# A change to a kernel

A Trainium2 kernel in raw Bass. Each change is traced through the code before it is run; then its result is given, and at the end why.

## The inputs

From the reference program:

~~~python
D_MODEL = 1024
BATCH = 1
SEQ = 256
DEPTH = 2
HEAD_DIM = 64
A_WIDTH = D_MODEL // 2
A_HEADS = A_WIDTH // HEAD_DIM
CHUNK = 128
B_WIDTH = D_MODEL // 2
CONV_WIDTH = 31
IN_WIDTH = 2 * A_WIDTH + 2 * B_WIDTH
ATTN_HEADS = D_MODEL // HEAD_DIM
DILATED_PATTERNS = ((128, 1), (512, 4), (2048, 16))
BLOCK = 128
ROPE_THETA = 10000.0
D_FF = 2816
FFN_CONV_WIDTH = 3
EPS = 1e-6
NEG = -1e30
DEPTH_2 = 1
N_BRANCH = 3
BRANCH_WIDTH = 512
SSM_HEADS = 8
SSM_HEAD_DIM = 64
SSM_INNER = 512
SSM_GROUPS = 2
SSM_STATE = 128
SSM_CONV = 4
SSD_CHUNK = 128
SSM_XBC = SSM_INNER + 2 * SSM_GROUPS * SSM_STATE
SB_HEADS = 4
SB_HEAD_DIM = 128
SB_INNER = 512
SB_BLOCK = 128
GDN_HEADS = 4
GDN_HEAD_DIM = 128
GDN_INNER = 512
GDN_CONV = 4
GDN_CHUNK = 64
MOE_GROUPS = 4
EXPERTS_PER_GROUP = 8
N_EXPERTS = 32
MOE_TOP_K = 2
EXPERT_FF = 512
MOE_BLOCK = 128
IN_SPLITS = (SSM_INNER, SSM_XBC, SSM_HEADS, 3 * SB_INNER, 3 * GDN_INNER, GDN_HEADS, GDN_HEADS, GDN_INNER, N_BRANCH * D_MODEL)
def setup_inputs(seed=0):
    out = dict(first_inputs(seed))
    for name, value in second_inputs(seed + 1).items():
        if name != "x":
            out[name + "_2"] = value
    return out
def setup_inputs(seed=0):
    import zlib
    import numpy as np
    out = dict(_drawn_inputs(seed))
    spreads = {}
    factors = {'even_b_in': 2.859,
     'even_v_ln_g': 6.631,
     'even_v_ln_b': 7.511,
     'even_b_s': 4.526,
     'even_conv_ln_g': 4.176,
     'even_conv_ln_b': 5.17,
     'odd_norm_g': 6.122,
     'ffn_norm_g': 2.906,
     'ffn_conv_b': 2.672,
     'norm_mix_2': 7.35,
     'norm_ffn_2': 6.083,
     'ssm_conv_b_2': 32.589,
     'ssm_d_2': 64.0,
     'ssm_norm_2': 29.573,
     'sb_q_norm_2': 8.0,
     'sb_k_norm_2': 8.0,
     'gdn_norm_2': 8.0,
     'b_group_2': 64.0,
     'b_router_2': 8.0}
    for name, (base, spread) in spreads.items():
        noise = np.random.default_rng([zlib.crc32(name.encode()), seed]).standard_normal(out[name].shape)
        drawn = base * np.exp(spread * noise) if base else spread * noise
        out[name] = jnp.asarray(drawn.astype(out[name].dtype))
    for name, factor in factors.items():
        out[name] = (out[name] * factor).astype(out[name].dtype)
    return out
~~~

## The kernel

This version passes the check below. Parts that the changes do not touch are left out, as marked.

~~~python
from contextlib import ExitStack
import numpy as np
import concourse.bass as bass
from concourse import mybir
F32 = mybir.dt.float32
F32R = mybir.dt.float32r
I32 = mybir.dt.int32
ALU = mybir.AluOpType
ACT = mybir.ActivationFunctionType
AX = mybir.AxisListType.X
ds = bass.ds
P = 128
T = 256
NT = T // P
D = 1024
KD = D // P
HALF = 512
KH = HALF // P
CONV = 31
FF = 2816
KF = FF // P
HEADS = 16
HD = 64
EPS = 1e-6
NEG = -1e30
RING = 4
ADA = 24
ARING = 3
E = 32
EG = 4
SLOTS = 64
# ... lines 32 to 45 left out
POOL_SLOT = 3
# ... lines 47 to 50 left out
def col_layout():
# ... lines 52 to 56 left out
    at, out = 0, {}
# ... lines 58 to 61 left out
def const_arrays():
# ... lines 63 to 74 left out
    def pattern_bias(q0, k0):
        q = q0 + np.arange(P)[:, None]
        k = k0 + np.arange(P)[None, :]
        n = np.zeros((P, P))
        for dil in (1, 4, 16):
# ... lines 80 to 86 stand in the diff
        "bias00": pattern_bias(0, 0), "bias10": pattern_bias(P, 0), "bias11": pattern_bias(P, P),
        "neg_causal": np.where(j <= t, 0.0, NEG),
        "upto64": (j <= t) & same, "ones64": same, "neg_causal64": np.where((j <= t) & same, 0.0, NEG),
        "before64": (j < t) & same,
        "iota": np.tile(np.arange(P) % SLOTS, (P, 1)), "iota_e": np.tile(np.arange(E), (P, 1)),
# ... lines 92 to 102 left out
class Seen:
    def __init__(self):
        self.n = {}
    def __call__(self, sem, k=1):
        self.n[sem.name] = self.n.get(sem.name, 0) + k
        return self.now(sem)
    def now(self, sem):
        return self.n.get(sem.name, 0)
class Arena:
    def __init__(self, tensor, size):
        self.t, self.at, self.size = tensor, 0, size
    def take(self, n):
        self.at += n
        assert self.at <= self.size, self.at
        return self.t[:, self.at - n:self.at]
def program(nc, A, out):
# ... lines 119 to 121 left out
    with ctx:
        def sb(name, shape, dt=F32):
            return ctx.enter_context(nc.sbuf_tensor(name, shape, dt))
        def sem(name):
            return ctx.enter_context(nc.semaphore(name))
        x = sb("x", [P, KD, T])
        h = sb("h", [P, KD, T])
        sq = sb("sq", [P, KD, T])
        rs = sb("rs", [P, 4, T])
        cat = sb("cat", [P, KD, T])
        ring = sb("ring", [P, RING, D])
        colp = sb("colp", [P, ncols])
        nconst = sum(v.shape[1] for v in consts.values())
# ... lines 135 to 141 stand in the diff
        flag_i = sb("flag_i", [P, 1], I32)[:, :]
        ARENA = 33008
        K, at = {}, 0
        for name, v in consts.items():
            K[name] = cst[:, at:at + v.shape[1]]
            at += v.shape[1]
        def col(name, i=0, n=1):
            a = cols[name][0] + i
            return colp[:, a:a + n]
        with ExitStack() as first_block:
            def sb1(name, shape, dt=F32, stack=first_block):
                return stack.enter_context(nc.sbuf_tensor(name, shape, dt))
            aring = sb1("aring", [P, ARING, 2 * D])
            w_hi, w_lo = sb1("w_hi", [P, RING, D], F32R), sb1("w_lo", [P, RING, D], F32R)
            r_hi, r_lo = sb1("r_hi", [P, KD, T], F32R), sb1("r_lo", [P, KD, T], F32R)
# ... lines 157 to 169 left out
        lin = [ctx.enter_context(nc.psum_tensor(f"lin{b}", [P, 512], F32)) for b in range(4)]
        stat = ctx.enter_context(nc.psum_tensor("stat", [P, 4, T], F32))
# ... lines 172 to 175 left out
        panel_done = sem("panel_done")
# ... lines 177 to 181 left out
        bank_free = [sem(f"bank_free{b}") for b in range(4)]
        sq_ready = sem("sq_ready")
        sums_ready = sem("sums_ready")
        ln_done = sem("ln_done")
        rs_ready = sem("rs_ready")
        mean_ready = sem("mean_ready")
        centred = sem("centred")
        h_ready = sem("h_ready")
        h_whole = sem("h_whole")
        r_hi_ready = sem("r_hi_ready")
# ... lines 192 to 220 left out
        modrow_ready = sem("modrow_ready")
        mod_turned = sem("mod_turned")
        mod_read = sem("mod_read")
        stored = sem("stored")
        events = {}
        def ev(name):
            if name not in events:
                events[name] = sem(name)
            return events[name]
# ... lines 230 to 255 left out
        S2.at = mark
# ... lines 257 to 279 left out
        class Panels:
            def __init__(self, eng):
                self.eng, self.n, self.free = eng, 0, [0] * 4
            def done(self, j=0, it=None, per=RING):
                self.eng.wait_ge(panel_done, self.n + j + 1 if it is None else it * per + (self.n + j + 1))
                return (self.n + j) % RING
            def taken(self, j, it=None, per=1):
                b = (self.n + j) % RING
                v = self.free[b] + j // RING + 1
                self.eng.wait_ge(bank_free[b], v if it is None else it * per + v)
            def advance(self, k):
                for _ in range(k):
                    self.free[self.n % RING] += 1
                    self.n += 1
            def advance_down(self):
                self.n += KF
                self.free = [f + 1 for f in self.free]
            def settled(self):
                for b in range(4):
                    self.eng.wait_ge(bank_free[b], self.free[b])
# ... lines 300 to 311 left out
        vt0 = a.take(NT * HALF).rearrange("p (c f) -> p c f", c=NT)
        ws0 = a.take(8 * P).rearrange("p (h t) -> p h t", h=8)
        wsm0 = a.take(8 * P).rearrange("p (h t) -> p h t", h=8)
        bs0 = a.take(4 * P).rearrange("p (j t) -> p j t", j=4)
        a = Arena(mixers_t, MIXERS)
# ... lines 317 to 322 stand in the diff
        s1 = a.take(4 * SC).rearrange("p (b s) -> p b s", b=4)
        p1 = a.take(4 * SC).rearrange("p (b s) -> p b s", b=4)
        pt1 = a.take(4 * SC).rearrange("p (b s) -> p b s", b=4)
        mx1 = a.take(2 * HEADS)
        l1 = a.take(2 * HEADS)
# ... lines 328 to 338 left out
        def _(sp):
# ... lines 340 to 342 left out
            def load_panel(j=None, it=None, per=RING):
# ... lines 344 to 347 left out
                elif it is not None:
                    sp.wait_ge(panel_done, it * per + (n - RING + 1))
                elif n >= RING:
                    sp.wait_ge(panel_done, n - RING + 1)
# ... lines 352 to 358 left out
            def load_panels(count):
                for _ in range(count):
                    load_panel()
            def load_loop(count):
                with sp.Fori(0, count // RING) as it:
                    for j in range(RING):
# ... lines 365 to 371 stand in the diff
                for a in range(n_ada[0], n_ada[0] + count):
                    if a >= ARING:
# ... lines 374 to 378 left out
            sp.dma_start(cst[:, early:], A["consts"][:, early:]).then_inc(extra_loaded, 16)
            sp.dma_start(rows[:, :], A["rows"].partition_broadcast(P)).then_inc(extra_loaded, 16)
# ... lines 381 to 441 left out
        def _(pe):
# ... lines 443 to 449 left out
            def bank(b, it=None, per=1, later=0):
                v = panels.free[b] + later
                if it is not None:
                    pe.wait_ge(bank_free[b], it * per + v)
                elif v:
                    pe.wait_ge(bank_free[b], v)
            def split_panel(j=0, it=None):
                n = panels.n + j
                wait_split(pe, n, it)
                return n % RING
            def split_matmul(o, w, r, start, stop):
                slot, c = w
                pe.matmul(o, w_hi[:, slot, c], r[0], start=start, stop=False, skip_group_check=True)
                pe.matmul(o, w_hi[:, slot, c], r[1], start=False, stop=False, skip_group_check=True)
                return pe.matmul(o, w_lo[:, slot, c], r[0], start=False, stop=stop, skip_group_check=True)
            def split_linear(b, first=False):
                for i in range(KD):
                    if first:
                        pe.wait_ge(h_ready, seen(h_ready))
                    mm = split_matmul(lin[b][:, 0:T], (b, slice(i * P, (i + 1) * P)), (r_hi[:, i, :], r_lo[:, i, :]),
                                      i == 0, i == KD - 1)
                mm.then_inc(panel_done, 1)
            def product(b, rhs, k=KD, first=False):
                w = ring[:, b, 0:k * P].rearrange("p (k n) -> p k n", k=k)
                for i in range(k):
                    if first:
                        pe.wait_ge(h_ready, seen(h_ready))
                    mm = pe.matmul(lin[b][:, 0:T], w[:, i, :], rhs[:, i, :], start=i == 0, stop=i == k - 1)
                mm.then_inc(panel_done, 1)
            def linear(rhs, count, k=KD, first=False):
                for m in range(count):
                    b = split_panel() if rhs is None else panel()
                    bank(b)
                    if rhs is None:
                        split_linear(b, first and m == 0)
                    else:
                        product(b, rhs, k, first and m == 0)
                    panels.advance(1)
            def stream_sum(tiles, into=0):
                if tiles[0] == 0 and seen.now(ln_done):
                    pe.wait_ge(ln_done, seen.now(ln_done))
                pe.wait_ge(sq_ready, seen(sq_ready))
                for m in tiles:
                    mm = pe.matmul(stat[:, 0, :], K["ones"], sq[:, m, :], start=m == 0, stop=m == KD - 1,
                                   skip_group_check=True)
# ... lines 495 to 500 stand in the diff
                    if m >= 2:
                        stream_sum([m - 2])
                for m in (KD - 2, KD - 1):
                    stream_sum([m])
            def sums(src, groups, k):
                pe.wait_ge(sq_ready, seen(sq_ready))
                if seen.now(ln_done):
                    pe.wait_ge(ln_done, seen.now(ln_done))
# ... lines 509 to 512 left out
                mm.then_inc(sums_ready, 1)
                seen(ln_done)
            def mean(src, dst):
# ... lines 516 to 530 stand in the diff
                        bank(b, it)
                        split_linear(b)
# ... lines 533 to 540 stand in the diff
                        mm = split_matmul(downbank(m // 2)[:, (m % 2) * T:(m % 2 + 1) * T], (b, slice(m * P, (m + 1) * P)),
                                          parts, first and m % 2 == 0, last)
                    mm.then_inc(panel_done, 1)
                for k in (0, 1):
                    pe.wait_ge(act_tile, base + k + 1)
                    down(split_panel(k), slice(k, k + 1), k == 0, False)
                with pe.Fori(0, 4) as it:
# ... lines 548 to 557 stand in the diff
                pe.wait_ge(act_tile, base + KF)
                ends = [(split_panel(k), [t[:, k, :] for t in (hid_hi, hid_lo)]) for k in (KF - 2, KF - 1)]
                for pair in range(4):
                    for n, (b, parts) in enumerate(ends):
# ... lines 562 to 564 left out
                        if pair == 3:
                            mm.then_inc(panel_done, 1)
                        elif n == 1:
# ... lines 568 to 577 stand in the diff
                    pe.wait_ge(ada_loaded[a % ARING], 16 * (a // ARING + 1))
                    for q in range(4):
                        mm = pe.matmul(bank[32 * q:32 * q + 32, :], c_act[:, k:k + 1].to_broadcast([P, 32]),
# ... lines 581 to 583 left out
            def modulation_columns(bank, chunk):
                pe.wait_ge(modrow_ready, chunk + 1)
                for i in range(4):
                    mm = pe.matmul(bank[:, 4 * i:4 * i + 4], modrow[:, chunk % 2, i * P:(i + 1) * P], K["ident"][:, 0:P:32],
                                   start=True, stop=True, skip_group_check=True)
                mm.then_inc(mod_turned, 1)
# ... lines 590 to 601 left out
            for b in range(4):
                pe.wait_ge(bank_free[b], v_taken[b])
# ... lines 604 to 627 left out
            modulation(statbank(1), 6, 2)
            pe.wait_ge(ya_ready, 1)
            modulation(mixbank(1), 8, 3)
# ... lines 631 to 649 stand in the diff
            panels.settled()
            for g in range(4):
                if g >= 2:
# ... lines 653 to 659 left out
            for i in range(HEADS + 3):
# ... lines 661 to 678 left out
                if i >= 3:
# ... lines 680 to 683 left out
                    o = lin[(g // 2) % 2][64 * (g % 2):64 * (g % 2) + 64, :]
                    v = [vt1[:, c, g * HD:(g + 1) * HD] for c in range(NT)]
                    pe.matmul(o[:, 0:P], v[0], pt1[:, g % 4, 0:P], start=True, stop=True, skip_group_check=True)
                    pe.matmul(o[:, P:T], v[0], pt1[:, g % 4, P:2 * P], start=True, stop=False, skip_group_check=True)
# ... lines 688 to 700 stand in the diff
                for i in range(KD):
                    if c == 0:
                        pe.wait_ge(h_ready, seen(h_ready))
# ... lines 704 to 902 left out
            branch_panels(2, 8, 12)
            pe.wait_ge(ev("yb2_done"), 1)
# ... lines 905 to 911 stand in the diff
                        pe.wait_ge(h_ready, seen(h_ready))
                    mm = pe.matmul(mixbank(0)[:, c * 36:(c + 1) * 36], h[:, i, c * P:(c + 1) * P], wsmall[:, i, 16:52],
# ... lines 914 to 1003 left out
        def _(act):
            seen = Seen()
            panels = Panels(act)
            def norm(src, tiles, groups=1, width=D):
                act.activation(sq[:, 0:tiles, :], src, ACT.Square).then_inc(sq_ready, 1)
                norm_rest(groups, width)
            next_split = [OUT0]
            def split_hi(upto):
                for n in range(next_split[0], upto):
                    next_split[0] = n + 1
                    if is_split(n):
                        act.wait_ge(panel_loaded[n % RING], 16 * (n // RING + 1))
                        act.wait_ge(panel_done, n - RING + 1)
                        act.activation(w_hi[:, n % RING, :], ring[:, n % RING, :], ACT.Copy).then_inc(w_hi_ready, 1)
            def split_hi_loop(n, it):
                act.wait_ge(panel_loaded[n % RING], it * 16 + 16 * (n // RING + 1))
                act.wait_ge(panel_done, it * RING + (n - RING + 1))
                act.activation(w_hi[:, n % RING, :], ring[:, n % RING, :], ACT.Copy).then_inc(w_hi_ready, 1)
            def round_rows():
# ... lines 1023 to 1047 stand in the diff
                    .then_inc(ln_done, 1)
                act.wait_ge(ln_done, seen(ln_done))
                act.activation(rs[:, at:at + groups, :], rs[:, at:at + groups, :], ACT.Exp, scale=-0.5).then_inc(rs_ready, 1)
            def take(dst, func=ACT.Copy, **kw):
                b = panels.done()
                act.activation(dst, lin[b][:, 0:T], func, **kw).then_inc(bank_free[b], 1)
                panels.advance(1)
                if panels.n > OUT0:
                    split_hi(panels.n + RING)
            def tap0(dst, b, w, bias):
                act.activation(dst, lin[b][:, 0:T], ACT.Identity, bias=bias, scale=w).then_inc(tap0_done, 1)
            def ffn(l, first=None):
                if first is not None:
                    first()
                w2 = cols["ffn_cw"][0] + (l * 3 + 2) * 2 * KF
                cb = cols["ffn_cb"][0] + l * 2 * KF
                act.activation(sgf[:, 0, 0:1], K["one"], ACT.Silu)
                with act.Fori(0, KF // 2) as it:
                    for j in range(4):
                        if j % 2 == 0:
                            act.wait_ge(act_tile, it * 2 + (1 + l * KF + j // 2))
                        b = panels.done(j, it)
                        tile = j // 2 + KF * (j % 2)
                        tap0(ub[:, j, :], b, colp[:, ds(it * 2 + (w2 + tile), 1)], colp[:, ds(it * 2 + (cb + tile), 1)])
                        if j % 2 == 1:
                            panels.taken(j - 1, it)
                            act.activation(sgf[:, j // 2, :], ub[:, j - 1, :], ACT.Silu).then_inc(silu_done, 1)
                        split_hi_loop(panels.n + j + RING, it)
                panels.advance(2 * KF)
                for n in range(4, 6):
                    split_hi_loop(panels.n + n, 0)
                with act.Fori(0, 4) as it:
                    for j in range(4):
                        split_hi_loop(panels.n + 6 + j, it)
                next_split[0] = panels.n + KF
                split_hi(min(panels.n + KF + 2, BLOCK2))
# ... lines 1084 to 1093 left out
            def modulation_row(bank, chunk):
                act.wait_ge(ada_done, 8 * (chunk + 1))
                if chunk == 2:
                    act.wait_ge(mod_turned, 1)
                act.activation(modrow[:, chunk % 2, :], bank, ACT.Copy).then_inc(modrow_ready, 1)
            def squares(k, n):
                act.wait_ge(centred, n)
                act.activation(sq[:, k:k + KH, :], (xc0, sg0)[n - 1], ACT.Square).then_inc(sq_ready, 1)
# ... lines 1102 to 1108 left out
            for j in range(KH):
                act.wait_ge(v_scaled, j + 1)
                act.activation(v0[:, j, :], v0[:, j, :], ACT.Identity, bias=col("vln_b", j)).then_inc(v_normed, 1)
# ... lines 1112 to 1115 left out
            act.activation(r_hi[:, 0:KH, :], cat[:, 0:KH, :], ACT.Copy).then_inc(yb_ready, 1)
            act.wait_ge(yb_normed, 1)
            for j in range(KH):
                act.activation(cat[:, KH + j, :], cv0[:, j, :], ACT.Silu, bias=col("cln_b", j)).then_inc(act_step, 1)
                act.wait_ge(act_step, seen(act_step))
                act.activation(r_hi[:, KH + j, :], cat[:, KH + j, :], ACT.Copy).then_inc(yb_ready, 1)
# ... lines 1122 to 1134 stand in the diff
                    if i >= 4:
                        act.wait_ge(pt_ready, i - 3)
                    for c, (a0, a1) in enumerate(((0, P), (P, 3 * P))):
                        ins = act.activation(p1[:, i % 4, a0:a1], s1[:, i % 4, a0:a1], ACT.Exp,
                                             bias=mx1[:, 2 * i + c:2 * i + c + 1], accum_out=l1[:, 2 * i + c:2 * i + c + 1])
                    ins.then_inc(exp_ready, 1)
                if i >= 2:
# ... lines 1142 to 1145 left out
                    act.activation(pt1[:, g % 4, :], statbank(g)[:, 0:SC], ACT.Copy).then_inc(pt_copied, 1)
# ... lines 1147 to 1155 left out
            def conv_tiles(dst, count, w, bias, done):
                for n in range(count + 1):
                    if n < count:
                        tap0(dst[:, n, :], panels.done(n), w(n), bias(n))
                    if n:
                        panels.taken(n - 1)
# ... lines 1162 to 1172 stand in the diff
                    act.activation(h[:, k, :], h[:, k, :], ACT.Identity, bias=mod[:, 3 * half * KD + k:3 * half * KD + k + 1])\
                        .then_inc(h_ready, 1)
            shifted(0)
# ... lines 1176 to 1181 left out
            act.activation(spl, spe, ACT.Ln, bias=K["one"]).then_inc(ev("small_act"), 1)
# ... lines 1183 to 1186 left out
            act.activation(eg, cums[:, :, 8:12], ACT.Exp).then_inc(ev("decays_ready"), 1)
# ... lines 1188 to 1190 left out
            def gates(i, first, last):
                if i != BRANCHES[0] and first == 0:
                    act.wait_ge(gated, 8 * BRANCHES.index(i))
                for j in range(first, last):
                    if j % 3:
                        b = panels.done()
                        act.activation(gates8[:, 2 * (j // 3) + j % 3 - 1, :], lin[b][:, 0:T], ACT.Tanh, scale=0.5)\
                            .then_inc(bank_free[b], 1)
                    panels.advance(1)
            take(sq_kv[:, 0, :])
            for k, ps in ((0, mixp), (1, stat)):
                act.wait_ge(ev("m_rows_ready"), k + 1)
                act.activation(m_er[:, 4 * k:4 * k + 4, :], ps[:, :, P:T], ACT.Exp).then_inc(ev("m_rows_exp"), 1)
# ... lines 1204 to 1287 left out
        def _(pool):
# ... lines 1289 to 1292 left out
            first = OUT0 + RING + (POOL_SLOT - OUT0) % RING
            with pool.Fori(0, (BLOCK2 - first + RING - 1) // RING) as it:
                pool.wait_ge(w_hi_ready, it * RING + (splits_before(first) + 1))
                pool.tensor_tensor(w_lo[:, POOL_SLOT, :], ring[:, POOL_SLOT, :], w_hi[:, POOL_SLOT, :].bitcast(F32),
                                   ALU.subtract).then_inc(w_split_pool, 1)
        @block.vector
        def _(dve):
            seen = Seen()
            panels = Panels(dve)
            def link(ins):
                ins.then_inc(dve_step, 1)
                dve.wait_ge(dve_step, seen(dve_step))
            next_split = [OUT0]
            def split_lo(upto):
                for n in range(next_split[0], upto):
                    next_split[0] = n + 1
                    if is_split(n):
                        split_lo_loop(n)
# ... lines 1311 to 1317 left out
            def split_stream(gain):
                dve.wait_ge(rs_ready, seen(rs_ready))
                for k in range(KD + 2):
                    if k < KD:
                        dve.scalar_tensor_tensor(h[:, k, :], x[:, k, :], gain(k), rs[:, 0, :], ALU.mult, ALU.mult)\
                            .then_inc(h_whole, 1)
                    if k >= 2:
# ... lines 1325 to 1330 stand in the diff
            def scale_stream(gain, event):
                dve.wait_ge(rs_ready, seen(rs_ready))
                for k in range(KD):
                    dve.scalar_tensor_tensor(h[:, k, :], x[:, k, :], gain(k), rs[:, 0, :], ALU.mult, ALU.mult).then_inc(event, 1)
            def residual(count, gate=None):
                for m in range(count):
# ... lines 1337 to 1341 left out
                    ins.then_inc(bank_free[b], 1)
# ... lines 1343 to 1345 left out
            def ffn(l):
# ... lines 1347 to 1349 left out
                first = cols["ffn_cw"][0] + l * 3 * 2 * KF
# ... lines 1351 to 1361 left out
                with dve.Fori(0, KF // 2) as it:
                    step = base
                    for j in range(4):
# ... lines 1365 to 1367 left out
                        dve.scalar_tensor_tensor(ub[:, j, 1:T], lin[b][:, 0:T - 1], colp[:, ds(it * 2 + (tile + 2 * KF), 1)],
                                                 ub[:, j, 1:T], ALU.mult, ALU.add).then_inc(dve_step, 1)
# ... lines 1370 to 1376 left out
                        dve.scalar_tensor_tensor(ub[:, j, 2:T], lin[b][:, 0:T - 2], colp[:, ds(it * 2 + tile, 1)],
                                                 ub[:, j, 2:T], ALU.mult, ALU.add).then_inc(bank_free[b], 1)
# ... lines 1379 to 1395 left out
                next_split[0] = panels.n + KF
                split_lo(min(panels.n + KF + 2, BLOCK2))
# ... lines 1398 to 1403 stand in the diff
                    else:
# ... lines 1405 to 1410 stand in the diff
                out, bias = (ap.rearrange("p (j i) -> p i j", j=4) for ap in (mod[:, 16 * chunk:16 * chunk + 16],
                                                                            col("b_ada", 16 * chunk, 16)))
                dve.tensor_tensor(out, bank[:, 0:16].rearrange("p (i j) -> p i j", i=4), bias, ALU.add).then_inc(mod_read, 1)
            for half in range(2):
                dve.memset(hc0[:, 2 * half:2 * half + 2, 0:PADC], 0.0).then_inc(act_tile, 1)
# ... lines 1416 to 1418 left out
            taps, last = [0] * KH, [0] * KH
            def gate_tile(j):
                panels.taken(0)
                b = panels.done(1)
                dve.scalar_tensor_tensor(hc0[:, j, PADC:], lin[b][:, 0:T], col("b_in", 8 + j), sg0[:, j, :], ALU.add, ALU.mult)\
                    .then_inc(bank_free[b], 1)
                panels.advance(2)
                dve.wait_ge(bank_free[b], panels.free[b])
            def convolve(tiles, rounds):
                for _ in range(rounds):
                    for j in tiles:
# ... lines 1430 to 1432 left out
                        else:
                            dve.wait_ge(conv_step, last[j])
# ... lines 1435 to 1437 left out
            def centre(dst, src, mean, n):
                dve.wait_ge(mean_ready, n)
                dve.tensor_tensor(dst, src, mean.unsqueeze(1).broadcast_to([P, KH, T]), ALU.subtract).then_inc(centred, 1)
# ... lines 1441 to 1457 left out
            dve.wait_ge(rs_ready, seen(rs_ready))
# ... lines 1459 to 1473 left out
            dve.wait_ge(rs_ready, seen(rs_ready))
# ... lines 1475 to 1477 left out
            for j in range(1 + KH):
                tiles = slice(0, KH) if j == 0 else slice(KH + j - 1, KH + j)
                dve.wait_ge(yb_ready, j + 1)
                dve.tensor_tensor(r_lo[:, tiles, :], cat[:, tiles, :], r_hi[:, tiles, :].bitcast(F32), ALU.subtract)\
# ... lines 1482 to 1501 stand in the diff
            a0 = list(K).index("bias00")
            bias_at = sum(v.shape[1] for v in list(consts.values())[:a0])
            bias = cst[:, bias_at:bias_at + SC]
            for i in range(HEADS + 3):
# ... lines 1506 to 1523 left out
                if i >= 4 and i % 2 == 0:
                    j = (i - 4) // 2
                    dve.wait_ge(o_ready, 2 * j + 2)
                    split_rows(j, lin[j % 2][:, 0:T]).then_inc(o_copied, 1)
# ... lines 1528 to 1548 stand in the diff
                    dve.wait_ge(tap0_done, convs[0] + n + 1)
                    for s in range(1, taps):
                        ins = dve.scalar_tensor_tensor(dst[:, n, s:T], lin[b][:, 0:T - s], tap_w(taps - 1 - s, n),
                                                       dst[:, n, s:T], ALU.mult, ALU.add)
                        if s < taps - 1:
                            link(ins)
                        else:
# ... lines 1556 to 1562 stand in the diff
            link(dve.tensor_tensor(spin, sm[:, :, 0:12], rows[:, a0:a0 + 12].unsqueeze(1).broadcast_to([P, NT, 12]), ALU.add))
            dve.tensor_copy(beta_in, sm[:, :, 12:16]).then_inc(ev("small_in"), 1)
            dve.wait_ge(ev("small_act"), 1)
            link(dve.scalar_tensor_tensor(spl, spin, 0.0, spl, ALU.max, ALU.add))
# ... lines 1567 to 1575 left out
            dve.tensor_tensor(gdif, cums[:, :, 12:16], cums[:, :, 8:12], ALU.subtract).then_inc(ev("cums_copied"), 1)
# ... lines 1577 to 1688 left out
            link(dve.tensor_tensor(flat(g_dt), masks("ident"), flat(g_dt), ALU.subtract))
# ... lines 1690 to 1692 left out
            dve.tensor_tensor(flat(g_d), masks("ident"), flat(g_d), ALU.subtract).then_inc(ev("g_d_ready"), 1)
# ... lines 1694 to 1742 left out
            dve.wait_ge(rs_ready, seen(rs_ready))
            dve.scalar_tensor_tensor(sq_kv[:, 0:4, :], sq_kv[:, 0:4, :], qn, rs[:, :, :], ALU.mult, ALU.mult).then_inc(ev("b_normed"), 1)
            dve.wait_ge(rs_ready, seen(rs_ready))
# ... lines 1746 to 1770 left out
            dve.tensor_copy(ybr[:, 4:8, :], stat[:, :, :]).then_inc(ev("yb2_done"), 1)
            gate_branch(2, 2)
            gate_branch(2, 3)
            for pair in range(4):
# ... lines 1775 to 1781 stand in the diff
            dve.memset(rankp, -1.0)
            dve.memset(wp, 0.0)
# ... lines 1784 to 1805 left out
            dve.tensor_tensor(r_ge, groups, wide(r_best, EG), ALU.subtract).then_inc(ev("route_in"), 1)
# ... lines 1807 to 1881 left out
def kernel(**inputs):
# ... lines 1883 to 1886 left out
    def tiles(v):
# ... lines 1888 to 1901 left out
    def ffn(l):
        up = columns(g["ffn_w_up"][l]).reshape(2, KF, P, D).transpose(1, 0, 2, 3).reshape(2 * KF, P, D)
        return [up, g["ffn_w_down"][l].reshape(KF, P, D)]
# ... lines 1905 to 1910 left out
    for first, end in ((XBC0, DT0), (Z0, XBC0), (GQ0, GAB0), (SB0, GQ0), (GG0, BR0)):
# ... lines 1912 to 1917 left out
    panels = _np.ascontiguousarray(_np.concatenate(stream, axis=0))
# ... lines 1919 to 1922 left out
    layout, _ = col_layout()
# ... lines 1924 to 1944 left out
~~~

## The check

Each version is built for the chip and then run in the instruction-level simulator with its race detector on. The run must end, and the outputs must be finite and agree with the reference within bounds. A version can fail by a data race, a semaphore race, a deadlock, NaN or inf, wrong values, a read of memory that it has not written, or a refusal by the build. The simulator fills memory that was never written with NaN and refuses most reads of bytes that still belong to an earlier tile.

## Change 1, to the kernel above

~~~diff
--- before.py
+++ after.py
@@ -80,7 +80,7 @@
             n += (k <= q) & ((q - k) % dil == 0) & ((q - k) // dil <= P)
         return np.where(n > 0, np.log(np.maximum(n, 1)), NEG)
     out = {
-        "eps": np.full((P, 1), EPS), "one": np.ones((P, 1)), "ones": np.ones((P, P)),
+        "eps": np.full((P, 1), EPS), "eps_sq": np.full((P, 1), EPS * EPS), "one": np.ones((P, 1)), "ones": np.ones((P, P)),
         "ident": j == t, "mean512": np.full((P, P), 1.0 / HALF),
         "upto": j <= t, "before": j < t, "after": j > t,
         "cos": np.cos(ang), "sin": np.sin(ang), "swap": swap,
@@ -135,7 +135,7 @@
         cst = sb("cst", [P, nconst])
         rows = sb("rows", [P, NROWS])
         mod = sb("mod", [P, 48])
-        gains = sb("gains", [P, 2 * KD])
+        gains = sb("gains", [P, 4 * KD])
         modrow = sb("modrow", [P, 2, 512])
         c_act = sb("c_act", [P, KD])
         wsmall = sb("wsmall", [P, KD, 52])
@@ -317,6 +317,7 @@
         qk1 = a.take(16 * T).rearrange("p (k t) -> p k t", k=16)
         qs1 = a.take(2 * T).rearrange("p (k t) -> p k t", k=2)
         rc1 = a.take(2 * T).rearrange("p (k t) -> p k t", k=2)
+        cos1, sin1 = a.take(T), a.take(T)
         v1 = a.take(8 * T).rearrange("p (k t) -> p k t", k=8)
         vt1 = a.take(NT * D).rearrange("p (c f) -> p c f", c=NT)
         SC = 3 * P
@@ -365,7 +366,7 @@
                         load_panel(j, it)
                 n_panels[0] += count
             sp.dma_start(x[:, :, :], A["x"]).then_inc(consts_loaded, 16)
-            early = 2 + P
+            early = 3 + P
             sp.dma_start(cst[:, 0:early], A["consts"][:, 0:early]).then_inc(consts_loaded, 16)
             sp.dma_start(colp[:, :], A["cols"]).then_inc(consts_loaded, 16)
             def load_ada(count):
@@ -495,6 +496,28 @@
                 if m == KD - 1:
                     mm.then_inc(sums_ready, 1)
                     seen(ln_done)
+            def weighted_sum(tiles):
+                for m in tiles:
+                    mm = pe.matmul(stat[:, 1, :], gains[:, 2 * KD + m:2 * KD + m + 1].to_broadcast([P, P]), sq[:, m, :],
+                                   start=False, stop=m == KD - 1, skip_group_check=True)
+                if m == KD - 1:
+                    mm.then_inc(sums_ready, 1)
+            def keep_warm(b, count):
+                pe.wait_ge(bank_free[b], panels.free[b])
+                for _ in range(count):
+                    pe.matmul(lin[b][:, :], K["ident"], cst[:, 0:512], start=True, stop=True, skip_group_check=True)
+            def opening_panel():
+                b = split_panel()
+                bank(b)
+                for i in range(KD):
+                    if i == KD - 2:
+                        stream_sum([4, 5])
+                        stream_sum([6, 7])
+                    pe.wait_ge(h_ready, seen(h_ready))
+                    mm = split_matmul(lin[b][:, 0:T], (b, slice(i * P, (i + 1) * P)), (r_hi[:, i, :], r_lo[:, i, :]),
+                                      i == 0, i == KD - 1)
+                mm.then_inc(panel_done, 1)
+                panels.advance(1)
             def project(rhs):
                 for m in range(KD):
                     linear(rhs, 1)
@@ -516,15 +539,21 @@
                 for i in range(KH):
                     mm = pe.matmul(dst, K["mean512"], src[:, i, :], start=i == 0, stop=i == KH - 1)
                 mm.then_inc(mean_ready, 1)
-            def keep_warm(b, count):
-                pe.wait_ge(bank_free[b], panels.free[b])
-                for _ in range(count):
-                    pe.matmul(lin[b][:, :], K["ident"], cst[:, 0:512], start=True, stop=True, skip_group_check=True)
-            def ffn(modulated=False):
-                for j in range(4):
+            def ffn(chunks, last):
+                opening = [split_panel(j) for j in (0, 1)]
+                for b in opening:
+                    bank(b)
+                for i in range(KD):
+                    pe.wait_ge(h_ready, seen(h_ready))
+                    for b in opening:
+                        mm = split_matmul(lin[b][:, 0:T], (b, slice(i * P, (i + 1) * P)), (r_hi[:, i, :], r_lo[:, i, :]),
+                                          i == 0, i == KD - 1)
+                        if i == KD - 1:
+                            mm.then_inc(panel_done, 1)
+                for j in (2, 3):
                     b = split_panel(j)
                     bank(b)
-                    split_linear(b, first=j == 0)
+                    split_linear(b)
                 with pe.Fori(1, KF // 2) as it:
                     for j in range(4):
                         b = split_panel(j, it)
@@ -533,8 +562,7 @@
                 panels.advance(2 * KF)
                 base = seen.now(act_tile)
                 seen(act_tile, KF)
-                if modulated:
-                    pe.wait_ge(modrow_ready, 2)
+                pe.wait_ge(modrow_ready, chunks[-1] + 1)
                 def down(b, k, first, last):
                     parts = [t[:, k, :].rearrange("p k t -> p (k t)") for t in (hid_hi, hid_lo)]
                     for m in range(KD):
@@ -548,10 +576,9 @@
                     for j in range(4):
                         pe.wait_ge(act_tile, it * 4 + (base + j + 3))
                         down(split_panel(j + 2, it), ds(it * 4 + (j + 2), 1), False, False)
-                if modulated:
-                    for chunk in range(2):
-                        pe.wait_ge(bank_free[chunk], panels.free[chunk])
-                        modulation_columns(lin[chunk], chunk)
+                for chunk in chunks:
+                    pe.wait_ge(bank_free[chunk], panels.free[chunk])
+                    modulation_columns(lin[chunk], chunk)
                 for k in range(18, KF - 2):
                     pe.wait_ge(act_tile, base + k + 1)
                     down(split_panel(k), slice(k, k + 1), False, False)
@@ -568,10 +595,13 @@
                             mm.then_inc(down_ready, 1)
                     if pair >= 2:
                         stream_sum([2 * pair - 4, 2 * pair - 3])
+                        if last:
+                            weighted_sum([2 * pair - 4, 2 * pair - 3])
                 panels.advance_down()
-                for b in (2, 3):
-                    stream_sum([2 * b, 2 * b + 1])
-                keep_warm(2, 4)
+                if last:
+                    for b in (2, 3):
+                        stream_sum([2 * b, 2 * b + 1])
+                        weighted_sum([2 * b, 2 * b + 1])
             def modulation(bank, first, count):
                 for a in range(first, first + count):
                     k = a % KD
@@ -631,19 +661,21 @@
             pe.wait_ge(r_split, 1 + KH)
             project(None)
             modulation(mixbank(1), 11, 5)
-            ffn(True)
+            ffn((0, 1), False)
             def swap_halves(n):
                 b = (qk_first + n) % 4
                 pe.wait_ge(bank_free[b], panels.free[b])
                 if n >= 2:
                     pe.wait_ge(qk_ready, n - 1)
+                else:
+                    pe.wait_ge(ln_done, seen.now(ln_done))
                 pe.matmul(stat[:, 2 * (n % 2), :], K["swap"], qs1[:, n % 2, :], start=True, stop=True)\
                     .then_inc(rot_ready, 1)
             qk_first = panels.n
-            for n in range(16):
-                linear(None, 1, first=n == 0)
-                if n:
-                    swap_halves(n - 1)
+            opening_panel()
+            for n in range(1, 16):
+                linear(None, 1)
+                swap_halves(n - 1)
             linear(None, 1)
             swap_halves(15)
             linear(None, 7)
@@ -688,13 +720,10 @@
                     pe.matmul(o[:, P:T], v[1], pt1[:, g % 4, 2 * P:3 * P], start=False, stop=True, skip_group_check=True)\
                         .then_inc(o_ready, 1)
             pe.wait_ge(o_copied, 8)
-            modulation_columns(lin[2], 2)
-            pe.wait_ge(mod_read, 3)
+            pe.wait_ge(modrow_ready, 3)
             project(None)
             keep_warm(panels.n % 4, 4)
-            ffn()
-            for m in range(KD):
-                stream_sum([m])
+            ffn((2,), True)
             keep_warm(2, 3)
             pe.wait_ge(extra_loaded, 80)
             for c in range(NT):
@@ -905,7 +934,6 @@
             branch_panels(1, 0, 12)
             panels.settled()
             project(merged)
-            keep_warm(panels.n % 4, 4)
             for c in range(NT):
                 for i in range(KD):
                     if c == 0:
@@ -1023,25 +1051,40 @@
                 for k in range(KD):
                     act.wait_ge(h_whole, seen(h_whole))
                     act.activation(r_hi[:, k, :], h[:, k, :], ACT.Copy).then_inc(r_hi_ready, 1)
-            def stream_norm(first=False, down=False, rows=True):
-                for m in range(0, KD, 2 if down else 1):
-                    if down:
-                        act.wait_ge(bank_free[m // 2], panels.free[m // 2] + 1)
-                    elif not first:
+            def stream_norm(first=False, rows=True):
+                for m in range(KD):
+                    if not first:
                         panels.taken(m)
-                    n = 2 if down else 1
-                    act.activation(sq[:, m:m + n, :], x[:, m:m + n, :], ACT.Square).then_inc(sq_ready, 1)
-                    if not (first or down):
+                    act.activation(sq[:, m, :], x[:, m, :], ACT.Square).then_inc(sq_ready, 1)
+                    if not first:
                         split_hi(min(panels.n + m + 5, panels.n + KD + 2))
-                if down:
-                    panels.advance_down()
-                elif not first:
+                if not first:
                     panels.advance(KD)
                 norm_rest(1, D)
                 if rows:
                     round_rows()
                 if not first:
                     split_hi(panels.n + 4)
+            def deferred_rows(gain):
+                for b in range(4):
+                    act.wait_ge(bank_free[b], panels.free[b] + 1)
+                    act.activation(sq[:, 2 * b:2 * b + 2, :], x[:, 2 * b:2 * b + 2, :], ACT.Square).then_inc(sq_ready, 1)
+                    for k in (2 * b, 2 * b + 1):
+                        act.activation(r_hi[:, k, :], x[:, k, :], ACT.Copy, scale=gain(k)).then_inc(r_hi_ready, 1)
+                panels.advance_down()
+                split_hi(panels.n + 4)
+                norm_rest(1, D)
+            def final_norms():
+                for b in range(4):
+                    act.wait_ge(bank_free[b], panels.free[b] + 1)
+                    act.activation(sq[:, 2 * b:2 * b + 2, :], x[:, 2 * b:2 * b + 2, :], ACT.Square).then_inc(sq_ready, 1)
+                panels.advance_down()
+                act.wait_ge(sums_ready, seen(sums_ready))
+                act.activation(rs[:, 1, :], stat[:, 0, :], ACT.Ln, bias=K["eps"], scale=1.0 / D)
+                act.wait_ge(sums_ready, seen(sums_ready))
+                act.activation(rs[:, 0, :], stat[:, 1, :], ACT.Ln, bias=K["eps_sq"], scale=1.0 / D).then_inc(ln_done, 1)
+                act.wait_ge(ln_done, seen(ln_done))
+                act.activation(rs[:, 0:2, :], rs[:, 0:2, :], ACT.Exp, scale=-0.5).then_inc(rs_ready, 1)
             def norm_rest(groups, width, at=0):
                 act.wait_ge(sums_ready, seen(sums_ready))
                 act.activation(rs[:, at:at + groups, :], stat[:, 0:groups, :], ACT.Ln, bias=K["eps"], scale=1.0 / width)\
@@ -1122,13 +1165,15 @@
             modulation_row(statbank(1), 0)
             stream_norm()
             ffn(0, lambda: modulation_row(mixbank(1), 1))
-            stream_norm(down=True)
+            deferred_rows(lambda k: col("odd_norm", k))
             for n in range(16):
                 if n >= 2:
                     act.wait_ge(qk_ready, n - 1)
                 take(qs1[:, n % 2, :])
             for n in range(8):
-                take(v1[:, n, :])
+                panels.done()
+                panels.advance(1)
+                split_hi(panels.n + RING)
             for i in range(HEADS + 2):
                 if i < HEADS:
                     act.wait_ge(max_ready, i + 1)
@@ -1162,11 +1207,7 @@
                         ins = act.activation(dst[:, n - 1, :], dst[:, n - 1, :], ACT.Silu)
                 ins.then_inc(done, 1)
                 panels.advance(count)
-            stream_norm(down=True, rows=False)
-            for m in range(KD):
-                act.wait_ge(ev("x_final"), m + 1)
-                act.activation(sq[:, m, :], x[:, m, :], ACT.Square).then_inc(sq_ready, 1)
-            norm_rest(1, D)
+            final_norms()
             def shifted(half):
                 for k in range(KD):
                     act.wait_ge(ev("h_scaled"), half * KD + k + 1)
@@ -1325,6 +1366,11 @@
                         dve.wait_ge(r_hi_ready, seen(r_hi_ready))
                         dve.tensor_tensor(r_lo[:, k - 2, :], h[:, k - 2, :], r_hi[:, k - 2, :].bitcast(F32), ALU.subtract)\
                             .then_inc(h_ready, 1)
+            def lower_rows(gain, tiles):
+                for k in tiles:
+                    dve.wait_ge(r_hi_ready, seen(r_hi_ready))
+                    dve.scalar_tensor_tensor(r_lo[:, k, :], x[:, k, :], gain(k), r_hi[:, k, :].bitcast(F32), ALU.mult,
+                                             ALU.subtract).then_inc(h_ready, 1)
             def split_rows(tiles, src):
                 link(dve.tensor_copy(r_hi[:, tiles, :], src))
                 return dve.tensor_tensor(r_lo[:, tiles, :], src, r_hi[:, tiles, :].bitcast(F32), ALU.subtract)
@@ -1398,6 +1444,17 @@
                 if l == 0:
                     modulations(lin[0], 0)
                     modulations(lin[1], 1)
+                else:
+                    modulations(lin[2], 2)
+                    dve.wait_ge(mod_read, 3)
+                    for half, name in ((0, "norm_mix"), (1, "norm_ffn")):
+                        link(dve.scalar_tensor_tensor(gains[:, half * KD:(half + 1) * KD],
+                                                      mod[:, (3 * half + 1) * KD:(3 * half + 2) * KD], 1.0, col(name, 0, KD),
+                                                      ALU.add, ALU.mult))
+                    final = col("final_norm", 0, KD)
+                    link(dve.tensor_tensor(gains[:, 3 * KD:4 * KD], gains[:, 0:KD], final, ALU.mult))
+                    link(dve.tensor_tensor(gains[:, 2 * KD:3 * KD], final, final, ALU.mult))
+                    link(dve.tensor_scalar(gains[:, 2 * KD:3 * KD], gains[:, 2 * KD:3 * KD], EPS, None, ALU.add))
                 for b in range(4):
                     if b < 3:
                         dve.wait_ge(down_ready, 3 * l + b + 1)
@@ -1405,6 +1462,10 @@
                         dve.wait_ge(panel_done, panels.n + KF)
                     dve.tensor_tensor(x[:, 2 * b:2 * b + 2, :], x[:, 2 * b:2 * b + 2, :],
                                       downbank(b).rearrange("p (m t) -> p m t", m=2), ALU.add).then_inc(bank_free[b], 1)
+                    if l == 0 and b:
+                        lower_rows(lambda k: col("odd_norm", k), (2 * b - 2, 2 * b - 1))
+                if l == 0:
+                    lower_rows(lambda k: col("odd_norm", k), (KD - 2, KD - 1))
                 panels.advance_down()
             def modulations(bank, chunk):
                 dve.wait_ge(mod_turned, chunk + 1)
@@ -1482,20 +1543,24 @@
                     .then_inc(r_split, 1)
             residual(8)
             ffn(0)
-            panels.settled()
-            split_stream(lambda k: col("odd_norm", k))
             split_lo(panels.n + 4)
+            dve.wait_ge(rs_ready, seen(rs_ready))
+            link(dve.tensor_tensor(cos1, K["cos"], rs[:, 0, :], ALU.mult))
+            link(dve.tensor_tensor(sin1, K["sin"], rs[:, 0, :], ALU.mult))
             for n in range(16):
                 panels.taken(0)
                 panels.advance(1)
-                link(dve.tensor_tensor(rc1[:, 0, :], qs1[:, n % 2, :], K["cos"], ALU.mult))
+                link(dve.tensor_tensor(rc1[:, 0, :], qs1[:, n % 2, :], cos1, ALU.mult))
                 dve.wait_ge(rot_ready, n + 1)
-                link(dve.tensor_tensor(rc1[:, 1, :], stat[:, 2 * (n % 2), :], K["sin"], ALU.mult))
+                link(dve.tensor_tensor(rc1[:, 1, :], stat[:, 2 * (n % 2), :], sin1, ALU.mult))
                 dve.tensor_tensor(qk1[:, n, :], rc1[:, 0, :], rc1[:, 1, :], ALU.add).then_inc(qk_ready, 1)
                 dve.wait_ge(qk_ready, n + 1)
                 split_lo(panels.n + 4)
-            panels.advance(8)
-            split_lo(panels.n)
+            for n in range(8):
+                b = panels.done()
+                dve.tensor_tensor(v1[:, n, :], lin[b][:, 0:T], rs[:, 0, :], ALU.mult).then_inc(bank_free[b], 1)
+                panels.advance(1)
+                split_lo(min(panels.n + 4, panels.n - n + 7))
             for g in range(4):
                 dve.wait_ge(vt1_ready, g + 1)
                 dve.tensor_copy(vt1[:, g // 2, (g % 2) * 512:(g % 2 + 1) * 512], mixbank(g)).then_inc(vt1_copied, 1)
@@ -1528,21 +1593,11 @@
                 if i == HEADS + 1:
                     split_lo(OUT1 + 1)
             split_lo(OUT1 + 4)
-            modulations(lin[2], 2)
-            dve.wait_ge(mod_read, 3)
-            for half, name in ((0, "norm_mix"), (1, "norm_ffn")):
-                link(dve.scalar_tensor_tensor(gains[:, half * KD:(half + 1) * KD], mod[:, (3 * half + 1) * KD:(3 * half + 2) * KD],
-                                              1.0, col(name, 0, KD), ALU.add, ALU.mult))
             residual(8)
             ffn(1)
             panels.settled()
-            dve.wait_ge(rs_ready, seen(rs_ready))
-            for k in range(KD):
-                dve.scalar_tensor_tensor(x[:, k, :], x[:, k, :], col("final_norm", k), rs[:, 0, :], ALU.mult, ALU.mult)\
-                    .then_inc(ev("x_final"), 1)
-            dve.wait_ge(ev("x_final"), KD)
-            def modulated(half):
-                scale_stream(lambda k: gains[:, half * KD + k:half * KD + k + 1], ev("h_scaled"))
+            def modulated(at):
+                scale_stream(lambda k: gains[:, at + k:at + k + 1], ev("h_scaled"))
             def conv_tiles(dst, count, tap_w, taps):
                 for n in range(count):
                     b = (panels.n + n) % 4
@@ -1556,7 +1611,11 @@
                             ins.then_inc(bank_free[b], 1)
                 convs[0] += count
                 panels.advance(count)
-            modulated(0)
+            modulated(3 * KD)
+            for k in range(KD):
+                dve.scalar_tensor_tensor(x[:, k, :], x[:, k, :], col("final_norm", k), rs[:, 1, :], ALU.mult, ALU.mult)\
+                    .then_inc(ev("x_final"), 1)
+            dve.wait_ge(ev("x_final"), KD)
             dve.wait_ge(ev("small_ready"), 1)
             sm = mixbank(0)[:, 0:32].rearrange("p (c n) -> p c n", c=NT)
             a0 = ROWS["dt_bias"][0]
@@ -1775,7 +1834,7 @@
                 gate_branch(1, pair)
             residual(8, lambda m: mod[:, 2 * KD + m:2 * KD + m + 1])
             panels.settled()
-            modulated(1)
+            modulated(KD)
             dve.memset(e_dT, 0.0).then_inc(M["dT"], 1)
             dve.memset(e_yb, 0.0).then_inc(M["yb"], 1)
             dve.memset(e_sg, 0.0).then_inc(M["hid"], 1)
~~~

### Trace

1. The hunks, in order.
- Constants: `eps_sq` is added, later offsets move by one, and `early` becomes 3 + P.
- `gains` grows to 4*KD columns. `cos1` and `sin1` take 2*T more from the `mixers_t` arena.
- PE: new `weighted_sum` into `stat[:, 1, :]` and `opening_panel`; `keep_warm` moves.
- PE `ffn(chunks, last)`: two panels open interleaved, the `modrow_ready` wait is general, `modulation_columns(lin[chunk], chunk)` covers chunk 2, and the tail sums run only when `last`.
- PE `swap_halves` gains an `ln_done` wait. `modulation_columns(lin[2], 2)` and the `mod_read` wait leave the attention tail. One `stream_sum` loop and one `keep_warm` go.
- ACT: new `deferred_rows` and `final_norms`; the v1 `take` is replaced by `panels.done()`.
- DVE: new `lower_rows`; the gains move into `ffn(1)`; `cos1`, `sin1` and v1 are scaled by `rs[:, 0, :]`; the `x_final` writes move after `modulated(3 * KD)`.

2. Constants. The columns are eps, eps_sq, one, ones, which is 3 + 128, equal to `early`. The definition of `MIXERS` is left out, so the arena sum cannot be formed.

3. Accumulation flags of `weighted_sum`. `stat` is `[P, 4, T]` fp32, so `stat[:, 0, :]` and `stat[:, 1, :]` fill one 2 KiB bank. Does `start=False` at m = 0 add onto stale data? `stream_sum([0, 1])` is issued first with `start=m == 0`. The Trainium skill, page PSUM — Partial Sum Buffer, states that such a matmul clears the written bits of the whole bank on the quadrants it writes, and that matmuls complete in program order. The first weighted matmul therefore overwrites, and m = 1 to 7 add on disjoint columns. No later start falls in that bank. The body of `downbank` is left out; the earlier code already summed into `stat[:, 0, :]` during the down panels.

4. The arithmetic. Let s = mean(x²) + eps and x2 = x·g/√s. Then mean(x2²) + eps = mean(x²g²)/s + eps. Multiplying by s gives mean(x²(g² + eps)) + eps². The code uses weights `final*final + EPS`, bias `eps_sq` and scale 1/D, so `rs[:, 0, :]` is the product of both reciprocal roots. `gains[:, 24:32]` = `gains[:, 0:8]`·final is what `modulated(3 * KD)` reads from the unscaled x. In layer 1 a per-token scale commutes with the projection and with the swap, so the `cos1`, `sin1` and v1 scaling is exact.

5. PE reads of `gains[:, 16:24]`. Is the DVE write ordered before them? The three `link` calls finish before DVE issues the residual for b = 0. That residual increments `bank_free[0]`, ACT waits on it and squares, and `stream_sum` waits on `sq_ready` before `weighted_sum` is issued. The chain closes. The `to_broadcast` stationary operand has the form of the `c_act` operand in `modulation`.

6. Chunk 2 moved into `ffn(1)`. PE waits on `bank_free[2] >= panels.free[2]` after `advance(2 * KF)`, so the last up panel has left `lin[2]`. DVE waits on `mod_turned >= 3` and then `mod_read >= 3`. PE's next write to `lin[2]` is `keep_warm(2, 3)`, behind `bank_free[2]` from residual b = 2, which DVE issues after that wait. The removed `pe.wait_ge(mod_read, 3)` guarded `lin[2]` against `project`, which no longer meets the columns of `modulation_columns` there; the `pe.wait_ge(modrow_ready, 3)` put in its place holds `project` behind ACT's read of the modulation row. Can this deadlock? DVE waits for `mod_turned` after its loop has given all 22 `act_tile` counts, and PE needs only those. For ffn(0), `chunks[-1] + 1` = 2 matches the old constant.

7. `deferred_rows` and `lower_rows`. ACT writes `r_hi[:, k, :]` after the `bank_free[b]` of the down residual, so every up-panel read of `r_hi` is long complete. ACT gives 8 `r_hi_ready` and DVE takes 8: (0,1) at b = 1, (2,3), (4,5), then (6,7). These give 8 `h_ready` to `opening_panel`. In that panel, i = 0 to 5 need residuals up to b = 3, which waits on `panel_done` from the last down panel, issued earlier. `sq_ready` is 4 increments against two waits in `ffn` and two in `opening_panel`. The first split panel was split within `ffn` (`panels.n + KF + 2`). ACT's `split_hi(panels.n + 4)` for panels n+2 and n+3 waits only on down panels. No cycle forms.

8. `stat` against `swap_halves`. n = 0 writes `stat[:, 0, :]`, which ACT's Ln reads. `stream_sum([6, 7])` has already run `seen(ln_done)`, so the new wait covers that Ln. For `qs1[:, 0, :]`, ACT's `take` raises `bank_free`, which both PE and DVE wait on. The removed `panels.settled()` on DVE guarded the reads of x in `split_stream`; `lower_rows` now reaches x through the residual, `bank_free` and `r_hi_ready`. `cos1` and `sin1` are written after `rs_ready` and linked before their first read.

9. The v1 loop. DVE now raises `bank_free[b]` after writing v1, and PE's `panels.settled()` waits on it. After the advance, `panels.n` = start + n + 1, so the bound is min(start + n + 5, start + 8): 5, 6, 7, 8, 8 and so on, ending where the old `split_lo(panels.n)` did. ACT's `split_hi` needs only `panel_done`.

10. `final_norms` and `ln_done`. In the last `ffn`, PE increments `sums_ready` twice at m = 7 but calls `seen(ln_done)` once, and ACT increments `ln_done` once. The old code had two and two, so the counts agree. The write of `rs[:, 1, :]` carries no increment of its own, but ACT's queue is in order and the Exp waits on `ln_done` from the second Ln.

11. The first Ln in `final_norms`. PE issues `stream_sum([6, 7])`, whose last matmul increments `sums_ready`, and then `weighted_sum([6, 7])`, two more matmuls writing `stat[:, 1, :]`. ACT waits for the first count only and runs `act.activation(rs[:, 1, :], stat[:, 0, :], ACT.Ln, ...)`. Does anything hold that read until the weighted matmuls end? The second `sums_ready` wait stands after it, and PE waits on nothing between the two calls. The read covers bytes 0 to 1023 of the bank and the writes cover bytes 1024 to 2047, all 128 partitions. The same skill page states that two engines on one bank and quadrant collide even on disjoint columns, a TensorE write against a ScalarE read included, and that guarding must go by bank. The two accesses are unordered. The passing code keeps to this rule: `swap_halves` uses `stat[:, 2 * (n % 2), :]` to alternate banks.

12. The moved `x_final` writes. They overwrite x after `scale_stream` reads it, and ACT's squares of x are complete through `rs_ready`. `dve.wait_ge(ev("x_final"), KD)` still matches 8 increments. The removed `keep_warm` carried only a `bank_free` wait, which no later instruction needs.

13. Weighing. Counts, flags and arithmetic close. The one open fault is step 11: a ScalarE read of the first `stat` bank released exactly as TensorE starts two further fp32 matmuls into the same bank, with no order on any schedule. The arena size is unseen and cannot carry a verdict. The forecast is a PSUM bank conflict at the end of the second `ffn`.

Verdict before the run: it fails with a data race (chance of passing: 27 in 100).

### Result

The version failed with a data race.

~~~text
PsumBankConflict: PSUM bank conflict (core 0): Activation READ(stat) and the earlier PE WRITE(stat) both use PSUM bank 4, partitions 0-31, and nothing orders them: the earlier instruction is PE instruction #4616 and engine Activation is only synchronized with PE instructions through #4614.
Prior Instruction I-3739 :  PE Matmult out=[dt.float32@stat_set+256:[[1024, 128], [1, 256]]] in=[dt.float32@sq_set+1792:[[2048, 128], [1, 256]], dt.float32@gains_set+23:[[32, 128], [0, 128]]] start_tensor_calc=False stop_tensor_calc=True tile_size=(128, 128) tile_position=(0, 0)  update:S[sums_ready]++1
Current Instruction I-8855 : ACT Activation wait:S[sums_ready]>=7 out=[dt.float32@rs_set+256:[[1024, 128], [1, 256]]] in=[dt.float32@stat_set:[[1024, 128], [1, 256]], dt.float32@cst_set:[[3523, 128], [1, 1]], 0.0009765625, 0] func=ActivationFunctionType.Ln 
~~~

## Trying a fix

Step 11. PE #4616, reading `gains_set+23`, is the m = 7 weighted matmul; ACT's `S[sums_ready]>=7` Ln is synchronized only through #4614. Both use bank 4. The repair makes the first Ln wait for the second increment too.

~~~diff
--- before.py
+++ after.py
@@ -1081,6 +1081,6 @@
                 panels.advance_down()
                 act.wait_ge(sums_ready, seen(sums_ready))
+                act.wait_ge(sums_ready, seen(sums_ready))
                 act.activation(rs[:, 1, :], stat[:, 0, :], ACT.Ln, bias=K["eps"], scale=1.0 / D)
-                act.wait_ge(sums_ready, seen(sums_ready))
                 act.activation(rs[:, 0, :], stat[:, 1, :], ACT.Ln, bias=K["eps_sq"], scale=1.0 / D).then_inc(ln_done, 1)
                 act.wait_ge(ln_done, seen(ln_done))
~~~

The first Ln now follows waits for 7 and 8, so both weighted matmuls are done before ACT reads either half of the bank. PE waits on nothing from ACT between its two increments, so no cycle arises, and all counts stay. The remaining risk is a later fault that this stop hid: the moved gains and `x_final` writes, accesses in left-out lines, or the rounding of the combined norm. The order of events printed speaks against a fault in the moved gains. Chance of passing: 84 in 100.

The patched version passed the check.

The run confirms that waiting for both `sums_ready` counts before the first Ln removes the conflict, and the check found no other fault behind it; the patched version was not run on a chip. The patch cures the fault and keeps every part of the change. The overlap that it removes, of the first Ln with the last two weighted matmuls, is the fault itself. PE could instead raise the first count after `weighted_sum([6, 7])`.

## Why change 1 failed

The rule comes from the Trainium skill, page PSUM — Partial Sum Buffer: two engines on one bank and quadrant collide even on disjoint columns. Before the change, PE's next write to that bank after this sum was the separate `stream_sum` loop, which first waited on `ln_done`. A chip could be harmed too, since nothing keeps the two accesses apart in time: by that page an overlap raises a collision error and the reader mostly gets wrong data.

The trace in hindsight. The forecast was right. Step 11 decided it, with the right pair and byte ranges. Step 1 undercounts: two `keep_warm` calls go, `keep_warm(2, 4)` in `ffn` and the one after `project(merged)`, and step 12 weighs only one of them. Step 5 names three `link` calls where four are written and five run; all stand before the residual, so its chain is not harmed. Step 6 says that PE needs only the `act_tile` counts before `modulation_columns`; it also waits on `modrow_ready`, `bank_free` and the splits of the down panels. Steps 7 and 9 leave out the `panel_loaded` wait in `split_hi`. None of these slips touches the verdict. Steps 2, 3 and 6 rested on left-out lines (`MIXERS`, `downbank`), steps 7 and 9 partly on the unprinted `wait_split` and `split_lo_loop`. The build accepted the kernel, which settles the arena doubt. The patched version keeps the `start=False` sum of step 3, the arithmetic of step 4, the gains chain of step 5 and the counts of steps 6 to 10, and its outputs agree with the reference, so these hold in the simulator.

To carry over. When a change adds a second matmul sum into another slice of a PSUM tensor, compute the 2 KiB bank of each slice. Every ScalarE or VectorE access to that bank must be ordered against every TensorE write to the bank in the same 32-partition quadrant, before or after it, not only against the sum that it reads.
